# A change to a kernel

A Trainium2 kernel in Tile. Each change is traced through the code before it is run; then its result is given, and at the end why.

## The inputs

From the reference program:

~~~python
D_MODEL = 1024
BATCH = 1
SEQ = 512
DEPTH = 2
DEC_BATCH = 8
DEC_SEQ = 8
PAST_LEN = 4096
PAGE_SIZE = 128
D_INNER = 2 * D_MODEL
SSD_HEAD_DIM = 64
SSD_HEADS = D_INNER // SSD_HEAD_DIM
SSD_GROUPS = 8
SSD_HPG = SSD_HEADS // SSD_GROUPS
D_STATE = 128
CONV_W = 4
CONV_DIM = D_INNER + 2 * SSD_GROUPS * D_STATE
SSD_IN_DIM = D_INNER + CONV_DIM + SSD_HEADS
CHUNK = 128
POOL_WINDOWS = (2, 4, 8, 16)
N_POOL_GROUPS = len(POOL_WINDOWS)
D_POOL = D_MODEL
POOL_GROUP_DIM = D_POOL // N_POOL_GROUPS
MAX_WIN = max(POOL_WINDOWS)
D_FF = 2816
N_SSD_LAYERS = (DEPTH + 1) // 2
N_POOL_LAYERS = DEPTH // 2
EPS = 1e-6
kernel_name = 'ssd_pool_macaron_decode'
_drawn_inputs = setup_inputs
def setup_inputs(seed: int = 0) -> dict:
    key = jax.random.key(seed)
    ks = jax.random.split(key, 24)
    f32 = jnp.float32
    def nrm(k, shape, scale):
        return jax.random.normal(k, shape, f32) * scale
    dt0 = jnp.exp(jax.random.uniform(ks[13], (N_SSD_LAYERS, SSD_HEADS), f32, math.log(1e-3), math.log(0.1)))
    return {
        'x_prompt': nrm(ks[0], (BATCH, SEQ, D_MODEL), 1.0),
        'x_sample': nrm(ks[1], (DEC_BATCH, DEC_SEQ, D_MODEL), 1.0),
        'state_ssm': nrm(ks[2], (N_SSD_LAYERS, DEC_BATCH, SSD_HEADS, SSD_HEAD_DIM, D_STATE), 0.1),
        'state_conv': nrm(ks[3], (N_SSD_LAYERS, DEC_BATCH, CONV_W - 1, CONV_DIM), 1.0),
        'state_pool': nrm(ks[4], (N_POOL_LAYERS, DEC_BATCH, MAX_WIN - 1, D_POOL), 1.0),
        'ffn_norm': 1.0 + nrm(ks[5], (DEPTH, 2, D_MODEL), 0.02),
        'ffn_w_gate': nrm(ks[6], (DEPTH, 2, D_MODEL, D_FF), D_MODEL ** -0.5),
        'ffn_w_up': nrm(ks[7], (DEPTH, 2, D_MODEL, D_FF), D_MODEL ** -0.5),
        'ffn_w_down': nrm(ks[8], (DEPTH, 2, D_FF, D_MODEL), D_FF ** -0.5),
        'mix_norm': 1.0 + nrm(ks[9], (DEPTH, D_MODEL), 0.02),
        'ssd_w_in': nrm(ks[10], (N_SSD_LAYERS, D_MODEL, SSD_IN_DIM), D_MODEL ** -0.5),
        'ssd_conv_w': nrm(ks[11], (N_SSD_LAYERS, CONV_W, CONV_DIM), CONV_W ** -0.5),
        'ssd_conv_b': nrm(ks[12], (N_SSD_LAYERS, CONV_DIM), 0.02),
        'ssd_dt_bias': dt0 + jnp.log(-jnp.expm1(-dt0)),
        'ssd_a_log': jnp.log(jax.random.uniform(ks[14], (N_SSD_LAYERS, SSD_HEADS), f32, 1.0, 16.0)),
        'ssd_d': 1.0 + nrm(ks[15], (N_SSD_LAYERS, SSD_HEADS), 0.1),
        'ssd_norm': 1.0 + nrm(ks[16], (N_SSD_LAYERS, D_INNER), 0.02),
        'ssd_w_out': nrm(ks[17], (N_SSD_LAYERS, D_INNER, D_MODEL), D_INNER ** -0.5),
        'pool_w_in': nrm(ks[18], (N_POOL_LAYERS, D_MODEL, D_POOL), D_MODEL ** -0.5),
        'pool_w_group': nrm(ks[19], (N_POOL_LAYERS, N_POOL_GROUPS, POOL_GROUP_DIM, POOL_GROUP_DIM), POOL_GROUP_DIM ** -0.5),
        'pool_scale': 1.0 + nrm(ks[20], (N_POOL_LAYERS, D_POOL), 0.1),
        'pool_w_out': nrm(ks[21], (N_POOL_LAYERS, D_POOL, D_MODEL), D_POOL ** -0.5),
        'final_norm': 1.0 + nrm(ks[22], (D_MODEL,), 0.02),
    }
def setup_inputs(seed=0):
    import zlib
    import numpy as np
    out = dict(_drawn_inputs(seed))
    spreads = {}
    factors = {'ffn_norm': 3.669, 'ssd_norm': 11.97, 'final_norm': 7.942, 'pool_scale': 5.481}
    for name, (base, spread) in spreads.items():
        noise = np.random.default_rng([zlib.crc32(name.encode()), seed]).standard_normal(out[name].shape)
        drawn = base * np.exp(spread * noise) if base else spread * noise
        out[name] = __import__('jax').numpy.asarray(drawn.astype(out[name].dtype))
    for name, factor in factors.items():
        out[name] = (out[name] * factor).astype(out[name].dtype)
    return out
~~~

## The kernel

This version passes the check below. Parts that the changes do not touch are left out, as marked.

~~~python
from contextlib import ExitStack
import concourse.bass as bass
import concourse.tile as tile
from concourse import mybir
from concourse.masks import make_identity
from concourse._compat import with_exitstack
F32 = mybir.dt.float32
F32R = mybir.dt.float32r
AF = mybir.ActivationFunctionType
ALU = mybir.AluOpType
AX = mybir.AxisListType
PSUM = bass.MemoryType.PSUM
DRAM = bass.MemoryType.DRAM
P = 128
D = 1024
KD = D // P
SEQ = 512
NB = 8
NS = 8
T = SEQ + NB * NS
HALF = T // 2
TAIL = SEQ - HALF
EPS = 1e-6
DORD = (0, 4, 1, 5, 2, 6, 3, 7)
BLOCKS = [(c * P, P) for c in range(4)] + [(SEQ, NB * NS)]
D_FF = 2816
D_INNER = 2048
CONV_DIM = 4096
HEADS = 32
DT0 = D_INNER + CONV_DIM
# ... lines 31 to 38 left out
def bc(ap, n):
    return ap.unsqueeze(ap.ndim).broadcast_to(list(ap.shape) + [n])
@with_exitstack
def trunk(ctx, tc, x_prompt, x_sample, state_ssm, state_conv, state_pool,
# ... lines 43 to 47 left out
    V, S, G, PE = nc.vector, nc.scalar, nc.gpsimd, nc.tensor
    const = ctx.enter_context(tc.tile_pool(name="const", bufs=1))
    res = ctx.enter_context(tc.tile_pool(name="res", bufs=1))
# ... lines 51 to 53 left out
    dram = ctx.enter_context(tc.tile_pool(name="dram", bufs=1, space=DRAM))
    psum = {}
    def banks(n):
        if psum:
            psum["st"].close()
        st = psum["st"] = ExitStack()
        psum["acc"] = st.enter_context(tc.tile_pool(name="pa", bufs=n, space=PSUM, reuse_waits="tile"))
        psum["misc"] = st.enter_context(tc.tile_pool(name="pm", bufs=8 - 2 * n, space=PSUM, reuse_waits="tile"))
    def acc_tile():
        return psum["acc"].tile([P, 2, 512], F32, name="acc2")
    def misc():
        return psum["misc"].tile([P, 512], F32, name="misc")
    banks(3)
    def halves(ap):
        return ap.rearrange("p (h t) -> p h t", h=2)
    ident = const.tile([P, P], F32, name="ident")
# ... lines 70 to 74 left out
    rb = res.tile([P, T], F32, name="rb")
    rb2 = halves(rb)
    vec = {}
    xs = ExitStack()
    xin = xs.enter_context(tc.tile_pool(name="xin", bufs=1, side="right", reuse_waits="tile"))
# ... lines 80 to 83 left out
    for name, src in (("ffn", ffn_norm.rearrange("a b (t p) -> (a b t) p", p=P)),
                      ("mix", mix_norm.rearrange("a (t p) -> (a t) p", p=P)),
                      ("fin", final_norm.rearrange("(t p) -> t p", p=P)),
                      ("cb", ssd_conv_b.rearrange("a (t p) -> (a t) p", p=P)),
                      ("sn", ssd_norm.rearrange("a (t p) -> (a t) p", p=P)),
                      ("ps", pool_scale.rearrange("a (t p) -> (a t) p", p=P))):
# ... lines 90 to 95 left out
    for hf in (0, 1):
        cs = slice(hf * 512, hf * 512 + 512)
# ... lines 98 to 100 left out
        for o, src, m in ((cols, rows, n), (cw, rows2, P)):
# ... lines 102 to 112 left out
    def col(name, i):
        j = vec[name] + i
        return cols[:, j:j + 1]
# ... lines 116 to 123 left out
        pt = misc()
        for c, (t0, n) in enumerate(BLOCKS):
# ... lines 126 to 128 left out
        V.tensor_scalar(out=m[:, 0:4], in0=pt[:, 0:4], scalar1=1.0 / width, scalar2=EPS, op0=ALU.mult, op1=ALU.add)
        V.tensor_scalar(out=m[0:64, 4:5], in0=pt[0:64, 4:5], scalar1=1.0 / width, scalar2=EPS, op0=ALU.mult, op1=ALU.add)
        r = sm.tile([P, 5], F32, name="rr")
        V.reciprocal(out=r, in_=m)
        S.activation(out=r, in_=r, func=AF.Sqrt)
        t = sm.tile([P, 5], F32, name="rt")
        V.tensor_tensor(out=t, in0=r, in1=r, op=ALU.mult)
        V.tensor_tensor(out=t, in0=t, in1=m, op=ALU.mult)
        V.tensor_scalar(out=t, in0=t, scalar1=-0.5, scalar2=1.5, op0=ALU.mult, op1=ALU.add)
        V.tensor_tensor(out=r, in0=r, in1=t, op=ALU.mult)
        return r
    def rbcast(r):
        pt, pt2 = misc(), misc()
        for c, (t0, n) in enumerate(BLOCKS):
# ... lines 143 to 147 left out
        S.copy(out=rb[:, 0:SEQ], in_=r0)
        S.copy(out=rb[:, SEQ:T], in_=r1)
    def norm(pool, gname, g0):
        hhi = pool.tile([P, KD, T], F32R, name="hhi")
        hlo = pool.tile([P, KD, T], F32R, name="hlo")
        for d in DORD:
            S.activation(out=hhi[:, d], in_=x[:, d], func=AF.Identity, scale=col(gname, g0 + d))
            V.scalar_tensor_tensor(out=hlo[:, d], in0=x[:, d], scalar=col(gname, g0 + d), in1=hhi[:, d].bitcast(F32), op0=ALU.mult, op1=ALU.subtract)
        rnorm()
# ... lines 157 to 196 stand in the diff
        n = shape[0] * shape[1]
        v = rw[:, 0:n].rearrange("p (k f) -> p k f", f=shape[1])
        nc.sync.dma_start(out=v, in_=src)
        return v
    def unit(src, eng=None):
        kn = src.shape[1]
        v = load(src, src.shape[1:])
        bl = [block(v[:, k:min(k + 4, kn)], eng) for k in range(0, kn, 4)]
        return [(bl[k // 4][:, 0, k % 4], bl[k // 4][:, 1, k % 4]) for k in range(kn)]
    def mm(pt, w, ahi, alo, ks, k0=0):
        n, kn = 0, len(ks)
        for k in ks:
            for lt, a in ((w[k][0], ahi), (w[k][0], alo), (w[k][1], ahi)):
                for h in range(2):
                    PE.matmul(out=pt[:, h, 0:HALF], lhsT=lt, rhs=a[:, k0 + k, h * HALF:(h + 1) * HALF],
                              start=n == 0, stop=n == 3 * kn - 1)
                n += 1
    def prep(wp, mats, n):
        st = []
        for v in mats:
            blk = [v[:, 0:4, 0:P], v[:, 4:8, 0:P], v[:, 0:4, P:2 * P], v[:, 4:8, P:2 * P]]
# ... lines 218 to 224 stand in the diff
        for i in range(n):
# ... lines 226 to 232 stand in the diff
            pt = acc_tile()
            for m in range(2):
                wb = w[i, m] if (i, m) in w else block(st[m][i])
                n = 0
                for k in range(4):
                    for j, h in ((0, 0), (0, 1), (1, 0)):
                        PE.matmul(out=pt[:, m, 0:HALF], lhsT=wb[:, j, k], rhs=hh[k, h][:, slot], start=n == 0, stop=n == 11)
                        n += 1
            return pt[:, :, 0:HALF]
        def add(o, a, b, e=V):
            e.tensor_tensor(out=o, in0=a, in1=b, op=ALU.add)
        def scale(e, o, h):
            e.tensor_tensor(out=o, in0=o, in1=rb2[:, h:h + 1].broadcast_to(list(o.shape)), op=ALU.mult)
        S.copy(out=e1, in_=prod(0, 0))
        c11 = out[:, :, 0, 0]
        add(c11, prod(1, 1), e1)
        scale(V, c11, 0)
        S.copy(out=e4, in_=prod(2, 6))
        add(u2, prod(3, 4), e1)
        add(e4, e4, u2, G)
        add(t5, prod(4, 3), u2)
        p7 = prod(5, 5)
# ... lines 255 to 261 stand in the diff
        scale(V, c12, 1)
        done(0)
    def kview(w):
        return w.rearrange("(k p) f -> p k f", p=P)
    def split(hi, lo, src, eng=None):
        S.copy(out=hi, in_=src)
        (eng or V).tensor_tensor(out=lo, in0=src, in1=hi.bitcast(F32), op=ALU.subtract)
# ... lines 269 to 275 left out
    def down(dp, wv, k0, kn, acts, order, scale, last, out=None, lo_eng=None):
        order = [order[n:n + 4] for n in range(0, kn, 4)]
        for d in range(0, KD // 2):
            wb = []
            for ks in order:
                rw = dp.tile([P, 4, 2, P], F32, name="rd", bufs=2)
                a, n = min(ks), len(ks)
                for h in range(2):
                    nc.sync.dma_start(out=rw[:, 0:n, h], in_=wv[:, k0 + a:k0 + a + n, (d + 4 * h) * P:(d + 4 * h + 1) * P])
                wb.append([block(rw[:, 0:n, h], lo_eng, dp) for h in range(2)])
            for h in range(2):
                pd = acc_tile()
                n = 0
                for g, ks in enumerate(order):
                    w = wb[g][h]
                    for k in ks:
                        ghi, glo = acts[k]
                        for lt, a in ((w[:, 0, k - min(ks)], ghi), (w[:, 0, k - min(ks)], glo), (w[:, 1, k - min(ks)], ghi)):
                            for q in range(2):
                                PE.matmul(out=pd[:, q, 0:HALF], lhsT=lt, rhs=a[:, q * HALF:(q + 1) * HALF], start=n == 0, stop=n == 3 * kn - 1)
                            n += 1
                add_x(d + 4 * h, pd, scale, last)
# ... lines 298 to 304 stand in the diff
        pre = start(0, 3)
        tail()
        with ExitStack() as hs:
            hp = hs.enter_context(tc.tile_pool(name="h", bufs=1, side="right", reuse_waits="tile"))
# ... lines 309 to 316 stand in the diff
                    S.activation(out=aj, in_=aj, func=AF.Silu)
# ... lines 318 to 337 stand in the diff
        ystack = ExitStack()
# ... lines 339 to 349 stand in the diff
            tails = sc.tile([P, 32, 27], F32, name="tails")
            bmask = sc.tile([96, 4], F32, name="bmask")
# ... lines 352 to 470 stand in the diff
                G.tensor_copy(out=es[:, :, 0:3], in_=cst[:, ct].rearrange("p (b e) -> p b e", e=3))
                V.tensor_tensor(out=ext[:, 3:3 + HALF], in0=pt[:, 0, 0:HALF], in1=rb[:, 0:HALF], op=ALU.mult)
                V.tensor_tensor(out=ext[:, 3 + HALF:XS0], in0=pt[:, 1, 0:TAIL], in1=rb[:, HALF:SEQ], op=ALU.mult)
                V.tensor_tensor(out=es[:, :, 3:XST], in0=pt[:, 1, TAIL:HALF].rearrange("p (b e) -> p b e", e=NS),
                                in1=rb[:, SEQ:T].rearrange("p (b e) -> p b e", e=NS), op=ALU.mult)
                G.tensor_copy(out=tails[:, ct, 0:3], in_=ext[:, SEQ:SEQ + 3])
                G.tensor_copy(out=tails[:, ct, 3:27].rearrange("p (b e) -> p b e", e=3), in_=es[:, :, XST - 3:XST])
                a = wk.tile([P, XW], F32, name="cacc")
                n = XS0 + NB * XST - 3
                S.activation(out=a[:, 0:n], in_=ext[:, 0:n], func=AF.Identity, scale=cw[:, ct:ct + 1], bias=col("cb", ct))
# ... lines 481 to 489 stand in the diff
                for q in range(2):
                    PE.transpose(out=pt[0:96, q * P:(q + 1) * P], in_=s3[:, q].rearrange("p a s -> p (a s)"), identity=ident)
            def pair(g, j, bt, ctl, bnat, bblk, cbs, xst, zs, yt):
                h0 = 4 * g + 2 * j
                pr = 2 * g + j
# ... lines 495 to 522 left out
                pt2 = misc()
# ... lines 524 to 537 left out
                stp = misc()
                for c in range(4):
                    PE.matmul(out=stp[:, c * P:(c + 1) * P], lhsT=bnat[:, c], rhs=xw[:, c].rearrange("s h p -> s (h p)"), start=True, stop=True)
                ht = wk.tile([P, 4, P], F32, name="ht", bufs=1)
                V.tensor_copy(out=ht[:, 0], in_=stp[:, 0:P])
# ... lines 543 to 549 stand in the diff
                    PE.matmul(out=pu[:, (c - 1) * P:c * P], lhsT=ht[:, c - 1], rhs=ctl[:, c * P:(c + 1) * P], start=True, stop=True)
                for b in range(NB):
                    o = SEQ - P + b * NS
                    PE.matmul(out=pu[:, o:o + NS], lhsT=h0t[:, b], rhs=ctl[:, SEQ + b * NS:SEQ + (b + 1) * NS], start=True, stop=True)
                py = misc()
# ... lines 555 to 566 left out
                fin = wk.tile([P, P], F32, name="fin")
                S.copy(out=fin, in_=pt[:, 0:P])
                nc.sync.dma_start(out=ssm_p[0, 0, h0:h0 + 2].rearrange("h p n -> (h p) n"), in_=fin)
                for q in range(2):
                    pt = misc()
                    PE.matmul(out=pt, lhsT=xw3[:, q].rearrange("s h p -> s (h p)"), rhs=bblk[:, q].rearrange("s b n -> s (b n)"), start=True, stop=True)
                    for i in range(4):
# ... lines 574 to 579 stand in the diff
                    mm(pd, unit(wout[:, k0:k0 + kn, d * P:(d + 1) * P], G), ynhi, ynlo, range(kn), k0 % 4)
                    add_x(d, pd, 1.0, k0 + kn == 16)
            prev = None
            for g in range(8):
                if g % 2 == 0:
                    ynh = yp.tile([P, 4, T], F32R, name="ynhi")
                    ynl = yp.tile([P, 4, T], F32R, name="ynlo")
                bt = gp.tile([P, T], F32, name="bt")
# ... lines 588 to 593 stand in the diff
                bblk = gp.tile([96, 2, 4, P], F32R, name="bblk")
                cbs = gp.tile([P, T], F32, name="cbs")
                pt = misc()
                for c in range(4):
                    PE.transpose(out=pt[:, c * P:(c + 1) * P], in_=bt[:, c * P:(c + 1) * P], identity=ident)
# ... lines 599 to 609 left out
                S.copy(out=cbs[:, 0:SEQ], in_=pt)
                pt = misc()
                PE.matmul(out=pt[0:64, 0:64], lhsT=bt[:, SEQ:T], rhs=ctl[:, SEQ:T], start=True, stop=True)
                S.copy(out=cbs[0:64, SEQ:T], in_=pt[0:64, 0:64])
                ys = []
# ... lines 615 to 620 stand in the diff
                    S.activation(out=zs, in_=zs, func=AF.Silu)
                    yt = wk.tile([P, T], F32, name="yt")
                    pair(g, j, bt, ctl, bnat, bblk, cbs, xst, zs, yt)
                    ys.append(yt)
                gacc = wk.tile([P, T], F32, name="gacc", bufs=1)
# ... lines 626 to 630 left out
                for j in range(2):
                    for cs, r_ in zip((slice(0, SEQ), slice(SEQ, T)), rg):
                        V.scalar_tensor_tensor(out=ys[j][:, cs], in0=ys[j][:, cs], scalar=col("sn", 2 * g + j), in1=r_, op0=ALU.mult, op1=ALU.mult)
                    split(ynh[:, 2 * (g % 2) + j], ynl[:, 2 * (g % 2) + j], ys[j])
                if prev:
                    outproj(*prev)
# ... lines 637 to 653 stand in the diff
        return finish
    def pool(tail):
        win, wout = kview(pool_w_in[0]), kview(pool_w_out[0])
        mstack = ExitStack()
        mp = mstack.enter_context(tc.tile_pool(name="pm", bufs=1, side="right", reuse_waits="tile"))
        with ExitStack() as st:
            hp = st.enter_context(tc.tile_pool(name="h", bufs=1, side="right", reuse_waits="tile"))
            tail()
            pp = st.enter_context(tc.tile_pool(name="pl", bufs=1, reuse_waits="tile"))
            wk = st.enter_context(tc.tile_pool(name="plw", bufs=2, reuse_waits="tile"))
            hhi, hlo = norm(hp, "mix", KD)
# ... lines 665 to 687 left out
                    V.scalar_tensor_tensor(out=halves(mlo[:, f % 4]), in0=pt[:, :, 0:HALF], scalar=col("ps", f), in1=halves(mhi[:, f % 4].bitcast(F32)),
                                           op0=ALU.mult, op1=ALU.subtract)
            prev = []
            for gk in (3, 2, 1, 0):
# ... lines 692 to 694 left out
                for j in range(2):
# ... lines 696 to 715 left out
                    src, sh = u, 1
                    while sh < w:
                        s = wk.tile([P, UW], F32, name="ws")
                        V.tensor_tensor(out=s[:, 2 * sh - 1:n], in0=src[:, 2 * sh - 1:n], in1=src[:, sh - 1:n - sh], op=ALU.add)
                        src, sh = s, 2 * sh
# ... lines 721 to 734 left out
            for d in range(KD):
                pd = acc_tile()
# ... lines 737 to 750 left out
    def output():
        op = ost.enter_context(tc.tile_pool(name="out", bufs=1, side="right", reuse_waits="tile"))
        wk = ost.enter_context(tc.tile_pool(name="outw", bufs=2, side="right", reuse_waits="tile"))
        yn.append(op.tile([P, 5, D], F32, name="yn"))
        def put(d):
            xg = wk.tile([P, T], F32, name="xg")
            V.tensor_scalar(out=xg, in0=x[:, d], scalar1=col("fin", d), scalar2=None, op0=ALU.mult)
            pt, pt2 = misc(), misc()
# ... lines 759 to 764 left out
            if d == DORD[-1]:
                r = rnat(sqacc, D)
                for c, (t0, n) in enumerate(BLOCKS):
# ... lines 768 to 772 left out
                    dst = y_prompt[0, t0:t0 + n] if c < 4 else y_sample.rearrange("b s d -> (b s) d")
                    nc.sync.dma_start(out=dst, in_=y)
        return put
    dst, fst, pools = ffn_pools()
    fin = ffn(0, 0, pools, first)
    fst.close()
    def end():
        fin()
        dst.close()
        banks(2)
# ... lines 783 to 795 stand in the diff
    psum["st"].close()
_INS = ["x_prompt", "x_sample", "state_ssm", "state_conv", "state_pool",
        "ffn_norm", "ffn_w_gate", "ffn_w_up", "ffn_w_down", "mix_norm",
        "ssd_w_in", "ssd_conv_w", "ssd_conv_b", "ssd_dt_bias", "ssd_a_log", "ssd_d", "ssd_norm", "ssd_w_out",
# ... lines 800 to 802 left out
def kernel(**inputs):
# ... lines 804 to 808 left out
    for name in _INS:
        a = np.ascontiguousarray(inputs[name])
        arrays[f"in_{name}"] = a
        args.append(nc.dram_tensor(f"in_{name}", a.shape, mybir.dt.from_np(a.dtype), kind="ExternalInput").ap())
    for i, shape in enumerate(_OUTS):
        args.append(nc.dram_tensor(f"out_{i}", shape, F32, kind="ExternalOutput").ap())
# ... lines 815 to 818 left out
~~~

## The check

Each version is built for the chip and then run in the instruction-level simulator with its race detector on. The run must end, and the outputs must be finite and agree with the reference within bounds. A version can fail by a data race, a semaphore race, a deadlock, NaN or inf, wrong values, a read of memory that it has not written, or a refusal by the build. The simulator fills memory that was never written with NaN and refuses most reads of bytes that still belong to an earlier tile. Tile gives a tile its slot at its first write; tiles of one tag take their slots in the order in which the code first writes them, while other ready work may be reordered; a deadlock over slots is found when the kernel is built.

## Change 1, to the kernel above

~~~diff
--- before.py
+++ after.py
@@ -157,40 +157,49 @@
         return hhi, hlo
     def wnorm(pool, fp, gname, g0):
         hh = {}
-        for k, j in ((3, 0), (3, 1), (2, 1), (2, 0), (1, 1), (1, 0), (0, 1), (0, 0)):
+        for k, j in ((0, 0), (0, 1), (1, 0), (1, 1), (2, 0), (2, 1), (3, 0), (3, 1)):
             hh[k, j] = pool.tile([P, 7, HALF], F32R, name=f"wh{k}{j}")
+        def fused(o, xs, g, sub):
+            V.scalar_tensor_tensor(out=o, in0=xs, scalar=g, in1=sub, op0=ALU.mult, op1=ALU.subtract)
+        def direct(slot, d0, h):
+            for k in range(4):
+                xs, g = halves(x[:, d0 + k])[:, h], col(gname, g0 + d0 + k)
+                S.activation(out=hh[k, 0][:, slot], in_=xs, func=AF.Identity, scale=g)
+                fused(hh[k, 1][:, slot], xs, g, hh[k, 0][:, slot].bitcast(F32))
+        def mixed(slot, k):
+            hi = hh[k, 0][:, slot]
+            S.copy(out=hi, in_=t[k][slot])
+            (G if slot in (3, 5) and k < 3 else V).tensor_tensor(out=hh[k, 1][:, slot], in0=t[k][slot], in1=hi.bitcast(F32), op=ALU.subtract)
+        direct(0, 0, 0)
+        direct(1, 4, 0)
+        fo = fp.tile([P, 2, 2, 2, HALF], F32, name="fo")
+        ee = [fp.tile([P, 2, HALF], F32, name=n) for n in ("e1", "e4", "u2", "t5")]
+        t = []
         for k in range(4):
+            q = [fo[:, k, 0, 0], fo[:, k, 0, 1], fo[:, k, 1, 0], fo[:, k, 1, 1]] if k < 2 else [ee[2 * k - 4 + a][:, b] for a in range(2) for b in range(2)]
+            t.append(dict(zip((3, 4, 5, 6), q)))
+            x1, x2 = halves(x[:, k]), halves(x[:, 4 + k])
             g1, g2 = col(gname, g0 + k), col(gname, g0 + 4 + k)
-            x1, x2 = halves(x[:, k]), halves(x[:, 4 + k])
-            hi, lo = hh[k, 0], hh[k, 1]
-            sc = fp.tile([P, 2, 2, 2, HALF], F32, name="fo")
-            t, y1, y2 = sc[:, 0].rearrange("p a b t -> p (a b) t"), sc[:, 1, 0], sc[:, 1, 1]
-            def sub(e, a, b, src):
-                e.tensor_tensor(out=lo[:, a:b], in0=src, in1=hi[:, a:b].bitcast(F32), op=ALU.subtract)
-            E = V if k == 3 else G
-            S.activation(out=y1, in_=x1, func=AF.Identity, scale=g1)
-            S.copy(out=hi[:, 0], in_=y1[:, 0])
-            sub(V, 0, 1, y1[:, 0:1])
-            E.tensor_tensor(out=t[:, 0], in0=y1[:, 1], in1=y1[:, 0], op=ALU.subtract)
-            S.copy(out=hi[:, 3], in_=t[:, 0])
-            sub(V, 3, 4, t[:, 0:1])
-            S.activation(out=y2, in_=x2, func=AF.Identity, scale=g2)
-            E.tensor_tensor(out=t[:, 1], in0=y2[:, 1], in1=t[:, 0], op=ALU.subtract)
-            E.tensor_tensor(out=t[:, 3], in0=y2[:, 0], in1=t[:, 1], op=ALU.subtract)
-            S.copy(out=hi[:, 1:3], in_=y2)
-            sub(V, 1, 3, y2)
-            S.copy(out=hi[:, 6], in_=t[:, 3])
-            sub(V, 6, 7, t[:, 3:4])
-            E.tensor_tensor(out=t[:, 2], in0=y2[:, 1], in1=y1[:, 1], op=ALU.subtract)
-            S.copy(out=hi[:, 4:6], in_=t[:, 1:3])
-            sub(V, 4, 6, t[:, 1:3])
+            (G if k < 3 else V).tensor_tensor(out=t[k][3], in0=x1[:, 1], in1=x1[:, 0], op=ALU.subtract)
+            S.activation(out=t[k][3], in_=t[k][3], func=AF.Identity, scale=g1)
+            fused(t[k][4], x2[:, 1], g2, t[k][3])
+            fused(t[k][6], x2[:, 0], g2, t[k][4])
+            fused(t[k][5], x1[:, 0], g1, t[k][4])
+            mixed(6, k)
+        for slot in (4, 3, 5):
+            for k in range(4):
+                mixed(slot, k)
+        direct(2, 4, 1)
         rnorm()
         return hh
     def block(src, eng=None, pool=None):
         w = (pool or spl).tile([P, 2, 4, P], F32R, name="wb")
         k = src.shape[1]
-        S.copy(out=w[:, 0, 0:k], in_=src)
-        (eng or V).tensor_tensor(out=w[:, 1, 0:k], in0=src, in1=w[:, 0, 0:k].bitcast(F32), op=ALU.subtract)
+        hi, lo = w[:, 0, 0:k], w[:, 1, 0:k]
+        if src.ndim == 4:
+            hi, lo = [a.rearrange("p k (c f) -> p k c f", c=src.shape[2]) for a in (hi, lo)]
+        S.copy(out=hi, in_=src)
+        (eng or V).tensor_tensor(out=lo, in0=src, in1=hi.bitcast(F32), op=ALU.subtract)
         return w
     def load(src, shape):
         rw = raw.tile([P, 2048], F32, name="raw")
@@ -218,7 +227,7 @@
             s = [wp.tile([P, 4, P], F32, name="ws", bufs=6) for _ in range(4)]
             G.tensor_tensor(out=s[0], in0=blk[2], in1=blk[3], op=ALU.add)
             G.tensor_tensor(out=s[1], in0=s[0], in1=blk[0], op=ALU.subtract)
-            G.tensor_tensor(out=s[2], in0=blk[0], in1=blk[2], op=ALU.subtract)
+            G.tensor_tensor(out=s[2], in0=blk[2], in1=blk[0], op=ALU.subtract)
             G.tensor_tensor(out=s[3], in0=blk[1], in1=s[1], op=ALU.subtract)
             st.append([blk[0], blk[1], blk[3], s[1], s[0], s[2], s[3]])
         w = {}
@@ -226,7 +235,7 @@
             for m, src in enumerate(st):
                 w[i, m] = block(src[i])
         return st, w
-    def wino(wp, pre, out, hh, done):
+    def wino(wp, pre, out, hh, done, eng):
         st, w = pre
         e1, e4, u2, t5 = [wp.tile([P, 2, HALF], F32, name=n) for n in ("e1", "e4", "u2", "t5")]
         def prod(i, slot):
@@ -255,7 +264,7 @@
         add(out[:, :, 1, 0], p7, e4)
         add(out[:, :, 1, 1], p7, t5)
         for m in range(2):
-            G.tensor_tensor(out=out[:, m, 1], in0=out[:, m, 1], in1=rb2, op=ALU.mult)
+            eng.tensor_tensor(out=out[:, m, 1], in0=out[:, m, 1], in1=rb2, op=ALU.mult)
         done(1)
         c12 = out[:, :, 0, 1]
         add(c12, prod(6, 2), t5)
@@ -298,7 +307,7 @@
                 if out:
                     out(d + 4 * h)
     def ffn(i, s, pools, tail, out=None):
-        dp, fp = pools
+        gp, dp, fp = pools
         wg, wu, wd = kview(ffn_w_gate[i, s]), kview(ffn_w_up[i, s]), kview(ffn_w_down[i, s])
         def start(p, n):
             return prep(fp, [load(w[:, :, p * 256:(p + 1) * 256], (8, 256)) for w in (wg, wu)], n)
@@ -309,8 +318,8 @@
             hh = wnorm(hp, fp, "ffn", (2 * i + s) * KD)
             g = {}
             for p in range(11):
-                ghi = dp.tile([P, 2, T], F32R, name="ghi", bufs=3)
-                glo = dp.tile([P, 2, T], F32R, name="glo", bufs=3)
+                ghi = gp.tile([P, 2, T], F32R, name="ghi")
+                glo = gp.tile([P, 2, T], F32R, name="glo")
                 o = fp.tile([P, 2, 2, 2, HALF], F32, name="fo")
                 def gate(j):
                     aj, bj = o[:, 0, j].rearrange("p h t -> p (h t)"), o[:, 1, j].rearrange("p h t -> p (h t)")
@@ -318,20 +327,21 @@
                     V.tensor_tensor(out=bj, in0=bj, in1=aj, op=ALU.mult)
                     split(ghi[:, j], glo[:, j], bj)
                     g[2 * p + j] = ghi[:, j], glo[:, j]
-                wino(fp, pre or start(p, 0), o, hh, gate)
+                wino(fp, pre or start(p, 0), o, hh, gate, V if p == 10 else G)
                 pre = None
                 if p % 2 == 0 and 0 < p < 10:
                     k0 = 2 * p - 4
                     down(dp, wd, k0, 4, [g[k0 + k] for k in range(4)], (0, 1, 2, 3), 0.5, False, lo_eng=G)
         def finish():
             o = out() if out else None
-            down(dp, wd, 16, 6, [g[k] for k in range(16, 22)], (0, 1, 2, 3, 5, 4), 0.5, True, o, G)
+            down(dp, wd, 16, 6, [g[k] for k in range(16, 22)], (0, 1, 2, 3, 5, 4), 0.5, True, o)
         return finish
     def ffn_pools():
         dst, fst = ExitStack(), ExitStack()
+        gp = dst.enter_context(tc.tile_pool(name="ffg", bufs=3, reuse_waits="tile"))
         dp = dst.enter_context(tc.tile_pool(name="ffd", bufs=3, reuse_waits="tile"))
         fp = fst.enter_context(tc.tile_pool(name="ffn", bufs=1, reuse_waits="tile"))
-        return dst, fst, (dp, fp)
+        return dst, fst, (gp, dp, fp)
     def ssd(tail):
         win = kview(ssd_w_in[0])
         wout = kview(ssd_w_out[0])
@@ -339,11 +349,14 @@
         yp = ystack.enter_context(tc.tile_pool(name="sy", bufs=1, side="right", reuse_waits="tile"))
         with ExitStack() as st:
             hp = st.enter_context(tc.tile_pool(name="h", bufs=1, side="right", reuse_waits="tile"))
+            rw = load(win[:, :, DT0:DT0 + HEADS], (8, HEADS))
+            wdt = [block(rw[:, k:k + 4].unsqueeze(2).broadcast_to([P, 4, 4, HEADS])) for k in (0, 4)]
+            wconv = {ct: unit(win[:, :, D_INNER + ct * P:D_INNER + ct * P + P], G) for ct in (16, 24)}
             tail()
             hhi, hlo = norm(hp, "mix", 0)
             sc = st.enter_context(tc.tile_pool(name="sc", bufs=1, reuse_waits="tile"))
             anat = sc.tile([P, 5, 3, HEADS], F32, name="anat")
-            decb = sc.tile([P, HEADS, 4], F32, name="decb")
+            decb = sc.tile([P, 4, HEADS], F32, name="decb")
             decp = sc.tile([P, 16, NB], F32, name="decp")
             dskp = sc.tile([P, 16], F32, name="dskp")
             cst = sc.tile([P, 32, 24], F32, name="cst")
@@ -352,119 +365,21 @@
             wsn = sc.tile([96, 2, HEADS], F32, name="wsn")
             ad = dram.tile([HEADS, T], F32, name="ad")
             ed = dram.tile([HEADS, T], F32, name="ed")
-            dd = dram.tile([HEADS, 4], F32, name="dd")
+            dd = dram.tile([P, 1], F32, name="dd")
             G.memset(bmask, 1.0)
             for k in range(3):
                 bm = bmask[32 * k:32 * (k + 1)]
                 G.affine_select(out=bm, in_=bm, pattern=[[-NS, 4]], compare_op=ALU.is_ge, fill=0.0, base=0, channel_multiplier=1)
                 G.affine_select(out=bm, in_=bm, pattern=[[NS, 4]], compare_op=ALU.is_ge, fill=0.0, base=NS - 1, channel_multiplier=-1)
-            with tc.tile_pool(name="dt", bufs=1, reuse_waits="tile") as dp:
-                crow = dp.tile([24, CONV_DIM], F32, name="crow")
-                nc.sync.dma_start(out=crow, in_=state_conv[0].rearrange("b t c -> (b t) c"))
-                for q in range(2):
-                    pt = misc()
-                    for i in range(16):
-                        ct = q * 16 + i
-                        PE.transpose(out=pt[:, i * 24:(i + 1) * 24], in_=crow[:, ct * P:(ct + 1) * P], identity=ident[0:24, 0:24])
-                    S.copy(out=cst[:, q * 16:(q + 1) * 16], in_=pt[:, 0:384].rearrange("p (i t) -> p i t", t=24))
-                vrow = dp.tile([3, HEADS], F32, name="vrow")
-                nc.sync.dma_start(out=vrow[0:1], in_=ssd_dt_bias)
-                nc.sync.dma_start(out=vrow[1:2], in_=ssd_a_log)
-                nc.sync.dma_start(out=vrow[2:3], in_=ssd_d)
-                pt = misc()
-                PE.transpose(out=pt[0:HEADS, 0:3], in_=vrow, identity=ident[0:3, 0:3])
-                hv = dp.tile([HEADS, 3], F32, name="hv")
-                V.tensor_copy(out=hv, in_=pt[0:HEADS, 0:3])
-                aneg = dp.tile([HEADS, 1], F32, name="aneg")
-                S.activation(out=aneg, in_=hv[:, 1:2], func=AF.Exp)
-                V.tensor_scalar(out=aneg, in0=aneg, scalar1=-1.0, scalar2=None, op0=ALU.mult)
-                sel = dp.tile([HEADS, 2, 64], F32, name="sel")
-                s2 = dp.tile([HEADS, 2], F32, name="s2")
-                mh = dp.tile([HEADS, 16], F32, name="mh")
-                idh = ident[0:HEADS, 0:HEADS]
-                V.tensor_reduce(out=s2, in_=idh.rearrange("h (a b) -> h b a", b=2), axis=AX.X, op=ALU.add)
-                V.tensor_reduce(out=mh, in_=idh.rearrange("h (a b) -> h a b", b=2), axis=AX.X, op=ALU.add)
-                V.tensor_copy(out=sel, in_=bc(s2, 64))
-                hi = dp.tile([P, 8, P], F32R, name="dhi")
-                lo = dp.tile([P, 8, P], F32R, name="dlo")
-                G.memset(hi.bitcast(F32), 0.0)
-                G.memset(lo.bitcast(F32), 0.0)
-                rw = load(win[:, :, DT0:DT0 + HEADS], (8, HEADS))
-                S.copy(out=hi[:, :, 0:HEADS], in_=rw)
-                V.tensor_tensor(out=lo[:, :, 0:HEADS], in0=rw, in1=hi[:, :, 0:HEADS].bitcast(F32), op=ALU.subtract)
-                pt = acc_tile()
-                mm(pt, [(hi[:, k], lo[:, k]) for k in range(8)], hhi, hlo, range(8))
-                def t32(name):
-                    return dp.tile([HEADS, T], F32, name=name)
-                v, e, u, q = t32("v"), t32("e"), t32("u"), t32("q")
-                V.tensor_tensor(out=halves(v), in0=pt[0:HEADS, :, 0:HALF], in1=rb2[0:HEADS], op=ALU.mult)
-                V.tensor_scalar(out=v, in0=v, scalar1=hv[:, 0:1], scalar2=None, op0=ALU.add)
-                S.activation(out=e, in_=v, func=AF.Abs)
-                S.activation(out=e, in_=e, func=AF.Exp, scale=-1.0)
-                V.tensor_scalar(out=u, in0=e, scalar1=2.0, scalar2=None, op0=ALU.add)
-                V.reciprocal(out=u, in_=u)
-                V.tensor_tensor(out=u, in0=u, in1=e, op=ALU.mult)
-                V.tensor_tensor(out=e, in0=u, in1=u, op=ALU.mult)
-                V.tensor_scalar(out=q, in0=e, scalar1=1.0 / 17, scalar2=1.0 / 15, op0=ALU.mult, op1=ALU.add)
-                for k in (13, 11, 9, 7, 5, 3, 1):
-                    V.tensor_tensor(out=q, in0=q, in1=e, op=ALU.mult)
-                    V.tensor_scalar(out=q, in0=q, scalar1=1.0 / k, scalar2=None, op0=ALU.add)
-                V.scalar_tensor_tensor(out=q, in0=q, scalar=2.0, in1=u, op0=ALU.mult, op1=ALU.mult)
-                V.scalar_tensor_tensor(out=q, in0=v, scalar=0.0, in1=q, op0=ALU.max, op1=ALU.add)
-                V.tensor_scalar(out=v, in0=q, scalar1=aneg, scalar2=None, op0=ALU.mult)
-                G.memset(e, 1.0)
-                G.memset(e[:, 0:SEQ:P], 0.0)
-                G.memset(e[:, SEQ:T:NS], 0.0)
-                ac = t32("ac")
-                V.tensor_tensor_scan(out=ac, data0=e, data1=v, initial=0.0, op0=ALU.mult, op1=ALU.add)
-                nc.scalar.dma_start(out=ad, in_=ac)
-                wd = t32("wd")
-                acp = ac[:, 0:SEQ].rearrange("h (c l) -> h c l", l=P)
-                acs = ac[:, SEQ:T].rearrange("h (c l) -> h c l", l=NS)
-                for a, n, o in ((acp, P, 0), (acs, NS, SEQ)):
-                    w_ = wd[:, o:o + a.shape[1] * n].rearrange("h (c l) -> h c l", l=n)
-                    V.tensor_tensor(out=w_, in0=a[:, :, n - 1:n].broadcast_to(list(a.shape)), in1=a, op=ALU.subtract)
-                S.activation(out=wd, in_=wd, func=AF.Exp)
-                V.tensor_tensor(out=wd, in0=wd, in1=q, op=ALU.mult)
-                S.activation(out=e, in_=ac, func=AF.Exp)
-                nc.scalar.dma_start(out=ed, in_=e)
-                de = dp.tile([HEADS, 4], F32, name="de")
-                V.tensor_copy(out=de, in_=e[:, P - 1:SEQ:P])
-                nc.scalar.dma_start(out=dd, in_=de)
-                nc.scalar.dma_start(out=decb.rearrange("p h c -> p (h c)"),
-                                    in_=dd.rearrange("h c -> (h c)").unsqueeze(0).broadcast_to([P, HEADS * 4]))
-                rhs = dp.tile([HEADS, 16, NB], F32, name="rhs")
-                V.tensor_tensor(out=rhs, in0=e[:, SEQ + NS - 1:T:NS].unsqueeze(1).broadcast_to([HEADS, 16, NB]), in1=bc(mh, NB), op=ALU.mult)
-                V.tensor_scalar(out=mh, in0=mh, scalar1=hv[:, 2:3], scalar2=None, op0=ALU.mult)
-                pt = misc()
-                self_ = sel.rearrange("h a b -> h (a b)")
-                PE.matmul(out=pt[:, 0:P], lhsT=self_, rhs=rhs.rearrange("h a b -> h (a b)"), start=True, stop=True)
-                PE.matmul(out=pt[:, P:P + 16], lhsT=self_, rhs=mh, start=True, stop=True)
-                V.tensor_copy(out=decp, in_=pt[:, 0:P].rearrange("p (a b) -> p a b", b=NB))
-                V.tensor_copy(out=dskp, in_=pt[:, P:P + 16])
-                pt, wst = misc(), misc()
-                for i, src in enumerate((ac, q, wd)):
-                    for c, (t0, n) in enumerate(BLOCKS):
-                        o = (c * 3 + i) * HEADS
-                        PE.transpose(out=pt[0:n, o:o + HEADS], in_=src[:, t0:t0 + n], identity=idh)
-                w3 = dp.tile([HEADS, 2, 3, 32], F32, name="w3")
-                V.tensor_copy(out=w3, in_=wd[:, SEQ:T].rearrange("h (q s) -> h q s", q=2).unsqueeze(2).broadcast_to([HEADS, 2, 3, 32]))
-                for k in range(2):
-                    PE.transpose(out=wst[0:96, k * HEADS:(k + 1) * HEADS], in_=w3[:, k].rearrange("h a s -> h (a s)"), identity=idh)
-                V.tensor_copy(out=wsn, in_=wst[0:96, 0:2 * HEADS].rearrange("s (q h) -> s q h", q=2))
-                af = anat.rearrange("p c i h -> p (c i h)")
-                V.tensor_copy(out=af[:, 0:384], in_=pt[:, 0:384])
-                V.tensor_copy(out=af[0:64, 384:480], in_=pt[0:64, 384:480])
-                V.tensor_scalar(out=anat[:, 0:4, 0], in0=anat[:, 0:4, 0], scalar1=-1.0, scalar2=None, op0=ALU.mult)
-                V.tensor_scalar(out=anat[0:64, 4, 0], in0=anat[0:64, 4, 0], scalar1=-1.0, scalar2=None, op0=ALU.mult)
+            dp = st.enter_context(tc.tile_pool(name="dt", bufs=1, reuse_waits="tile"))
             gp = st.enter_context(tc.tile_pool(name="sg", bufs=1, reuse_waits="tile"))
             wk = st.enter_context(tc.tile_pool(name="swk", bufs=2, reuse_waits="tile"))
-            def proj(c0):
+            def proj(c0, w=None):
                 pt = acc_tile()
-                mm(pt, unit(win[:, :, c0:c0 + P], G), hhi, hlo, range(8))
+                mm(pt, w or unit(win[:, :, c0:c0 + P], G), hhi, hlo, DORD)
                 return pt
-            def conv(ct, dst):
-                pt = proj(D_INNER + ct * P)
+            def conv_in(ct):
+                pt = proj(D_INNER + ct * P, wconv.pop(ct, None))
                 ext = wk.tile([P, XW], F32, name="ext")
                 es = ext[:, XS0:XS0 + NB * XST].rearrange("p (b e) -> p b e", e=XST)
                 G.memset(ext[:, 0:3], 0.0)
@@ -481,9 +396,121 @@
                 for k in range(1, 4):
                     V.scalar_tensor_tensor(out=a[:, 0:n], in0=ext[:, k:k + n], scalar=cw[:, k * 32 + ct:k * 32 + ct + 1], in1=a[:, 0:n],
                                            op0=ALU.mult, op1=ALU.add)
+                return a
+            def conv(ct, dst):
+                a = pre.pop(ct, None) or conv_in(ct)
                 S.activation(out=dst[:, 0:SEQ], in_=a[:, 0:SEQ], func=AF.Silu)
                 S.activation(out=dst[:, SEQ:T].rearrange("p (b e) -> p b e", e=NS),
                              in_=a[:, XS0:XS0 + NB * XST].rearrange("p (b e) -> p b e", e=XST)[:, :, 0:NS], func=AF.Silu)
+            for q in range(4):
+                crow = dp.tile([27, 2, 512], F32, name="crow")
+                cf = crow[0:24].rearrange("t a b -> t (a b)")
+                nc.sync.dma_start(out=cf, in_=state_conv[0].rearrange("b t c -> (b t) c")[:, q * 1024:(q + 1) * 1024])
+                pt = misc()
+                for i in range(8):
+                    PE.transpose(out=pt[:, i * 24:(i + 1) * 24], in_=cf[:, i * P:(i + 1) * P], identity=ident[0:24, 0:24])
+                S.copy(out=cst[:, q * 8:(q + 1) * 8], in_=pt[:, 0:192].rearrange("p (i t) -> p i t", t=24))
+            pd = acc_tile()
+            mm(pd, [(wdt[k // 4][:, 0, k % 4], wdt[k // 4][:, 1, k % 4]) for k in range(8)], hhi, hlo, DORD)
+            vrow = dp.tile([3, 4, HEADS], F32, name="vrow")
+            for i, src in enumerate((ssd_dt_bias, ssd_a_log, ssd_d)):
+                nc.scalar.dma_start(out=vrow[i:i + 1], in_=src.unsqueeze(1).broadcast_to([1, 4, HEADS]))
+            pt = misc()
+            PE.transpose(out=pt[:, 0:3], in_=vrow.rearrange("i c h -> i (c h)"), identity=ident[0:3, 0:3])
+            hv = dp.tile([P, 3], F32, name="hv")
+            V.tensor_copy(out=hv, in_=pt[:, 0:3])
+            aneg = dp.tile([P, 1], F32, name="aneg")
+            S.activation(out=aneg, in_=hv[:, 1:2], func=AF.Exp)
+            V.tensor_scalar(out=aneg, in0=aneg, scalar1=-1.0, scalar2=None, op0=ALU.mult)
+            idh = dp.tile([64, HEADS], F32, name="idh")
+            V.tensor_reduce(out=idh, in_=ident[0:64, 0:64].rearrange("h (q j) -> h j q", q=2), axis=AX.X, op=ALU.add)
+            sel = dp.tile([64, 2, 64], F32, name="sel")
+            s2 = dp.tile([64, 2], F32, name="s2")
+            mh = dp.tile([64, 16], F32, name="mh")
+            V.tensor_reduce(out=s2, in_=idh.rearrange("h (a b) -> h b a", b=2), axis=AX.X, op=ALU.add)
+            V.tensor_reduce(out=mh, in_=idh.rearrange("h (a b) -> h a b", b=2), axis=AX.X, op=ALU.add)
+            V.tensor_copy(out=sel, in_=bc(s2, 64))
+            rhs = dp.tile([64, 16, NB], F32, name="rhs")
+            G.memset(rhs, 0.0)
+            LW = P + 32
+            def t128(name):
+                return dp.tile([P, LW], F32, name=name)
+            v, e, u, q = t128("v"), t128("e"), t128("u"), t128("q")
+            V.memset(v[64:P, P:LW], 0.0)
+            for c in range(4):
+                ps = slice(32 * c, 32 * c + 32)
+                for t0, n, o in ((c * P, P, 0), (SEQ + 32 * c, 32, P)):
+                    if t0 >= T:
+                        continue
+                    while n:
+                        h = t0 // HALF
+                        k = min(n, (h + 1) * HALF - t0)
+                        V.tensor_tensor(out=v[ps, o:o + k], in0=pd[ps, h, t0 - h * HALF:t0 - h * HALF + k], in1=rb[ps, t0:t0 + k], op=ALU.mult)
+                        t0, n, o = t0 + k, n - k, o + k
+            pre = {}
+            for ct in (16, 24):
+                pre[ct] = conv_in(ct)
+            V.tensor_scalar(out=v, in0=v, scalar1=hv[:, 0:1], scalar2=None, op0=ALU.add)
+            S.activation(out=e, in_=v, func=AF.Abs)
+            S.activation(out=e, in_=e, func=AF.Exp, scale=-1.0)
+            V.tensor_scalar(out=u, in0=e, scalar1=2.0, scalar2=None, op0=ALU.add)
+            V.reciprocal(out=u, in_=u)
+            V.tensor_tensor(out=u, in0=u, in1=e, op=ALU.mult)
+            V.tensor_tensor(out=e, in0=u, in1=u, op=ALU.mult)
+            V.tensor_scalar(out=q, in0=e, scalar1=1.0 / 17, scalar2=1.0 / 15, op0=ALU.mult, op1=ALU.add)
+            for k in (13, 11, 9, 7, 5, 3, 1):
+                V.tensor_tensor(out=q, in0=q, in1=e, op=ALU.mult)
+                V.tensor_scalar(out=q, in0=q, scalar1=1.0 / k, scalar2=None, op0=ALU.add)
+            V.scalar_tensor_tensor(out=q, in0=q, scalar=2.0, in1=u, op0=ALU.mult, op1=ALU.mult)
+            V.scalar_tensor_tensor(out=q, in0=v, scalar=0.0, in1=q, op0=ALU.max, op1=ALU.add)
+            V.tensor_scalar(out=v, in0=q, scalar1=aneg, scalar2=None, op0=ALU.mult)
+            G.memset(e, 1.0)
+            G.memset(e[:, 0:1], 0.0)
+            G.memset(e[:, P:LW:NS], 0.0)
+            ac = t128("ac")
+            V.tensor_tensor_scan(out=ac, data0=e, data1=v, initial=0.0, op0=ALU.mult, op1=ALU.add)
+            def spill(dst, src):
+                for c in range(4):
+                    nc.scalar.dma_start(out=dst[:, c * P:(c + 1) * P], in_=src[32 * c:32 * c + 32, 0:P])
+                for c in range(2):
+                    nc.scalar.dma_start(out=dst[:, SEQ + 32 * c:SEQ + 32 * c + 32], in_=src[32 * c:32 * c + 32, P:LW])
+            spill(ad, ac)
+            wd = t128("wd")
+            V.tensor_scalar(out=wd[:, 0:P], in0=ac[:, 0:P], scalar1=ac[:, P - 1:P], scalar2=-1.0, op0=ALU.subtract, op1=ALU.mult)
+            acs = ac[:, P:LW].rearrange("h (c l) -> h c l", l=NS)
+            V.tensor_tensor(out=wd[:, P:LW].rearrange("h (c l) -> h c l", l=NS), in0=acs[:, :, NS - 1:NS].broadcast_to(list(acs.shape)), in1=acs, op=ALU.subtract)
+            S.activation(out=wd, in_=wd, func=AF.Exp)
+            V.tensor_tensor(out=wd, in0=wd, in1=q, op=ALU.mult)
+            S.activation(out=e, in_=ac, func=AF.Exp)
+            spill(ed, e)
+            nc.scalar.dma_start(out=dd, in_=e[:, P - 1:P])
+            nc.scalar.dma_start(out=decb.rearrange("p c h -> p (c h)"), in_=dd.rearrange("a b -> b a").broadcast_to([P, P]))
+            for r in range(2):
+                ps = slice(32 * r, 32 * r + 32)
+                V.tensor_tensor(out=rhs[ps, :, 4 * r:4 * r + 4], in0=e[ps, P + NS - 1:LW:NS].unsqueeze(1).broadcast_to([32, 16, 4]), in1=bc(mh[ps], 4), op=ALU.mult)
+            V.tensor_scalar(out=mh[0:32], in0=mh[0:32], scalar1=hv[0:32, 2:3], scalar2=None, op0=ALU.mult)
+            pt = misc()
+            self_ = sel.rearrange("h a b -> h (a b)")
+            PE.matmul(out=pt[:, 0:P], lhsT=self_, rhs=rhs.rearrange("h a b -> h (a b)"), start=True, stop=True)
+            PE.matmul(out=pt[:, P:P + 16], lhsT=self_[0:32], rhs=mh[0:32], start=True, stop=True)
+            V.tensor_copy(out=decp, in_=pt[:, 0:P].rearrange("p (a b) -> p a b", b=NB))
+            V.tensor_copy(out=dskp, in_=pt[:, P:P + 16])
+            pt, pt2 = misc(), misc()
+            for i, src in enumerate((ac, q, wd)):
+                PE.transpose(out=pt[:, i * P:(i + 1) * P], in_=src[:, 0:P], identity=ident)
+                for r in range(2):
+                    ps = slice(32 * r, 32 * r + 32)
+                    PE.matmul(out=pt2[ps, i * HEADS:(i + 1) * HEADS], lhsT=src[ps, P:LW], rhs=ident[ps, ps], start=True, stop=True)
+            w3 = dp.tile([64, 3, 32], F32, name="w3")
+            V.tensor_copy(out=w3, in_=wd[0:64, P:LW].unsqueeze(1).broadcast_to([64, 3, 32]))
+            for r in range(2):
+                ps = slice(32 * r, 32 * r + 32)
+                PE.matmul(out=pt2[0:96, P + r * HEADS:P + (r + 1) * HEADS], lhsT=w3[ps].rearrange("h a s -> h (a s)"), rhs=ident[ps, ps], start=True, stop=True)
+            V.tensor_copy(out=wsn, in_=pt2[0:96, P:P + 64].rearrange("s (q h) -> s q h", q=2))
+            V.tensor_copy(out=anat[:, 0:4], in_=pt[:, 0:384].rearrange("p (i c h) -> p c i h", i=3, c=4))
+            V.tensor_copy(out=anat[0:64, 4], in_=pt2[0:64, 0:96].rearrange("p (i h) -> p i h", i=3))
+            V.tensor_scalar(out=anat[:, 0:4, 0], in0=anat[:, 0:4, 0], scalar1=-1.0, scalar2=None, op0=ALU.mult)
+            V.tensor_scalar(out=anat[0:64, 4, 0], in0=anat[0:64, 4, 0], scalar1=-1.0, scalar2=None, op0=ALU.mult)
             def stack(pt, src):
                 s3 = wk.tile([P, 2, 3, 32], F32, name="s3", bufs=1)
                 G.tensor_copy(out=s3, in_=src[:, SEQ:T].rearrange("p (q s) -> p q s", q=2).unsqueeze(2).broadcast_to([P, 2, 3, 32]))
@@ -543,7 +570,7 @@
                 for c in range(1, 4):
                     for h2 in range(2):
                         s_ = slice(64 * h2, 64 * h2 + 64)
-                        V.scalar_tensor_tensor(out=ht[:, c, s_], in0=ht[:, c - 1, s_], scalar=decb[:, h0 + h2, c:c + 1],
+                        V.scalar_tensor_tensor(out=ht[:, c, s_], in0=ht[:, c - 1, s_], scalar=decb[:, c, h0 + h2:h0 + h2 + 1],
                                                in1=stp[:, c * P + 64 * h2:c * P + 64 * h2 + 64], op0=ALU.mult, op1=ALU.add)
                 pu = misc()
                 for c in range(1, 4):
@@ -574,6 +601,17 @@
                         b = 4 * q + i
                         V.scalar_tensor_tensor(out=nat[:, b], in0=nat[:, b], scalar=decp[:, pr, b:b + 1], in1=pt[:, i * P:(i + 1) * P], op0=ALU.mult, op1=ALU.add)
                 nc.sync.dma_start(out=ssm_s[0, :, h0:h0 + 2].rearrange("b h p n -> (h p) b n"), in_=nat)
+            def conv_state(q):
+                ncv = dp.tile([27, 2, 512], F32, name="crow")
+                for a in range(2):
+                    pt = misc()
+                    for i in range(4):
+                        PE.transpose(out=pt[0:27, i * P:(i + 1) * P], in_=tails[:, 8 * q + 4 * a + i], identity=ident)
+                    S.copy(out=ncv[:, a], in_=pt[0:27])
+                cs = slice(q * 1024, (q + 1) * 1024)
+                nf = ncv.rearrange("t a b -> t (a b)")
+                nc.sync.dma_start(out=conv_p[0, 0, :, cs], in_=nf[0:3])
+                nc.sync.dma_start(out=conv_s[0].rearrange("b t c -> (b t) c")[:, cs], in_=nf[3:27])
             def outproj(k0, kn, ynhi, ynlo):
                 for d in range(KD):
                     pd = acc_tile()
@@ -588,6 +626,9 @@
                 ctl = gp.tile([P, T], F32, name="ctl")
                 conv(16 + g, bt)
                 conv(24 + g, ctl)
+                if g == 7:
+                    conv_state(2)
+                    conv_state(3)
                 bnat = gp.tile([P, 4, P], F32, name="bnat")
                 bns = gp.tile([96, 2, P], F32, name="bns")
                 bsp = gp.tile([96, 2, P], F32, name="bsp")
@@ -615,6 +656,8 @@
                 for j in range(2):
                     xst = wk.tile([P, T], F32, name="xst")
                     conv(2 * g + j, xst)
+                    if 2 * g + j in (9, 15):
+                        conv_state(g // 5)
                     pz = proj((2 * g + j) * P)
                     zs = wk.tile([P, T], F32, name="zs")
                     V.tensor_tensor(out=halves(zs), in0=pz[:, :, 0:HALF], in1=rb2, op=ALU.mult)
@@ -637,17 +680,6 @@
                     prev = None
                 if g % 2 or g == 6:
                     prev = (12, 2, ynh, ynl) if g == 6 else (14, 2, ynh, ynl) if g == 7 else (2 * g - 2, 4, ynh, ynl)
-            ncv = gp.tile([27, 4, 512], F32, name="ncv")
-            for q in range(8):
-                pt = misc()
-                for i in range(4):
-                    PE.transpose(out=pt[0:27, i * P:(i + 1) * P], in_=tails[:, 4 * q + i], identity=ident)
-                S.copy(out=ncv[:, q % 4], in_=pt[0:27])
-                if q % 4 == 3:
-                    cs = slice((q // 4) * 2048, (q // 4 + 1) * 2048)
-                    nf = ncv.rearrange("t a b -> t (a b)")
-                    nc.sync.dma_start(out=conv_p[0, 0, :, cs], in_=nf[0:3])
-                    nc.sync.dma_start(out=conv_s[0].rearrange("b t c -> (b t) c")[:, cs], in_=nf[3:27])
         def finish(dp):
             down(dp, wout, 14, 2, [(ynh[:, k], ynl[:, k]) for k in (2, 3)], (0, 1), 1.0, True)
             ystack.close()
@@ -783,13 +815,13 @@
     fin2 = ssd(end)
     banks(3)
     dst, fst, pools = ffn_pools()
-    fin = ffn(0, 1, pools, lambda: fin2(pools[0]))
+    fin = ffn(0, 1, pools, lambda: fin2(pools[1]))
     fin = ffn(1, 0, pools, fin)
     fst.close()
     fin2 = pool(end)
     banks(3)
     dst, fst, pools = ffn_pools()
-    ffn(1, 1, pools, lambda: fin2(pools[0]), output)()
+    ffn(1, 1, pools, lambda: fin2(pools[1]), output)()
     ost.close()
     fst.close()
     dst.close()
~~~

### Trace

1. Hunks in order.
- `wnorm`: new build of the 7 slots of `hh[k, j]`; scratch `t` lives in `fp` tags "fo", "e1", "e4", "u2", "t5"; slot 5 gets a new formula.
- `block`: accepts a 4-D `src`.
- `prep`: sign of `s[2]` flipped.
- `wino`: engine argument for the `rb2` multiply.
- `ffn`, `ffn_pools`: `ghi`/`glo` move to new pool "ffg", bufs=3; last `down` subtracts on V.
- `ssd` head: `wdt` (2 blocks) and `wconv` (2 units, 4 blocks) are written before `tail()`, tags "raw" and "wb" of `spl`.
- `decb` becomes [P, 4, HEADS], `dd` [P, 1]; pool "dt" stays open through the mixer.
- dt block rebuilt on 128 partitions (partition = 32·chunk + head), width LW = 160; PSUM tiles `pd`, `pt`, `pt2`.
- `pair` reads `decb[:, c, h]`.
- `conv_state(q)` reuses tag "crow"; the old `ncv` loop goes.
- `fin2(pools[1])`.

2. Does the `wnorm` algebra hold? With y1 = g1·x1 and y2 = g2·x2, the old slots were 0 = y1[0], 1 = y2[0], 2 = y2[1], 3 = y1[1]−y1[0], 4 = y2[1]−slot3, 6 = y2[0]−slot4, 5 = y2[1]−y1[1]. New: `direct(0,0,0)`, `direct(1,4,0)`, `direct(2,4,1)` and slots 3, 4, 6 agree. `fused(t[k][5], x1[:, 0], g1, t[k][4])` = y1[0] − y2[1] + y1[1] − y1[0] = y1[1] − y2[1], the old value negated. `prod(5, 5)` pairs slot 5 with `st[m][5]` = `s[2]`, also negated, so the product is unchanged.

3. Scratch tags. k = 0, 1 use the eight rows of `fo`; k = 2 uses `ee[0], ee[1]`, k = 3 `ee[2], ee[3]`. `prep` ran earlier and does not touch these tags. `wino` first writes `e1` after `wnorm`'s reads are issued, so bufs=1 releases in order.

4. `ghi` slots, bufs=3: `down` at p=2 frees p=0,1, at p=8 frees p=6,7, and `finish` reads p=8,9,10. Three live at most.

5. Six "wb" tiles held before `tail()`: enough slots? `spl`'s size is left out. `prep(…, n=3)` makes 3×2 = 6 blocks before a `tail()` in the passing code, so 6 slots likely exist. `tail` is `end`, whose `down` passes `dp` to `block`, so it takes none from `spl`. The next `spl` block (`conv(0, xst)`) comes after `mm(pd, …)` and `conv_in(16)`, `conv_in(24)` release theirs.

6. 4-D `block`: `src` is [P,4,4,32] with a zero step; `hi` is viewed `p k (c f)` with c=4. Output partition 32c+h is then head h for every c.

7. Filling `v`, HALF = 288. c=0: tokens 0–127, h=0; samples 512–543 at h=1, column 224. c=2: t0=256 gives k=32 from h=0, then 96 from h=1 columns 0–95; its sample t0=576 ≥ T is skipped. c=3: t0=384, h=1 columns 96–223. `V.memset(v[64:P, P:LW], 0.0)` covers the skipped corner. Every byte of `v` has a writer, and `pd[ps]` and `rb[ps]` start on the same partition.

8. `pre`: defined before the first `conv` call. Two "cacc" tiles are held and `wk` has bufs=2; `conv(16, bt)` and `conv(24, ctl)` consume them at g=0 before the third is written. `pre.pop(ct, None) or …` and `w or unit(…)` test a tile and a list. `cst` is written by the four "crow" trips (q·8…q·8+7) ahead of `conv_in`.

9. Scan, spill, decay. Resets at column 0 and at 128, 136, 144, 152 match chunk and batch starts. `spill` puts rows 32c…32c+31 into columns c·128 and samples into 512+32c, covering all 576. `dd[32c+h]` = e[·,127], broadcast into `decb` as (c h); `decb[:, c, h0+h2]` is the old `decb[:, h, c]`. `(ac − last)·(−1)` = last − ac, as before.

10. `decp`. `idh[h, j]` = 1 for j = h mod 32. `rhs` is zeroed, and r fills batch columns 4r…4r+3 from columns 135, 143, 151, 159. The K=64 matmul sums over both halves, the off-half terms being zero. Its neighbour, `lhsT=self_[0:32]`, writes the same bank from partition 0 also; both use the rows starting at 0, so they are not disjoint row tiles.

11. The writes into `pt2`, one `misc()` tile of [P, 512] fp32, which is one 2 KiB bank.
`PE.matmul(out=pt2[ps, i*HEADS:…], lhsT=src[ps, P:LW], rhs=ident[ps, ps])`: r=0 is row tile 0 writing quadrant 0; r=1 has operands from partition 32, row tile 32, writing quadrant 1. Same bank, different row tiles, back to back, though in different quadrants.
Then the `w3` pair:
- r=0: `lhsT=w3[0:32]`, K=32, M=96, out `pt2[0:96, 128:160]`, quadrants 0–2.
- r=1: `lhsT=w3[32:64]`, row tile 32, out `pt2[0:96, 160:192]`, quadrants 0–2.

Is anything between them? They are adjacent on TensorE, both depend only on the single `V.tensor_copy(out=w3, …)`, and their columns are disjoint, so no data dependency joins them. The Trainium skill, "TensorE: Matmul & The Clock Gate", says matmuls in distinct row groups run concurrently, a few ns apart; program order of start and end does not keep them from overlapping. The Trainium skill, "PSUM — Partial Sum Buffer", says different row tiles may not access one bank at the same time, that software must synchronise them, and that two such writes of one tiling mode into one bank × quadrant raise the collision error at 4 or more fp32 columns. These write 32 columns each. Tile gives two TensorE instructions queue order only, and both writes are in one tile. This is a bank conflict between row tiles.

12. Values there, apart from the conflict: `start=True` clears bits only and nothing accumulates; `pt2[0:64, 0:96]` and `pt2[0:96, 128:192]` are fully written before the copies into `anat[0:64, 4]` and `wsn`. `pt` columns are (i, c, h), matching the rearrange.

13. `conv_state`. ct=9 (g=4) gives q=0, needing tails 0–7, written. g=7 gives q=2, 3, needing 16–31, the last being ct 23 and 31 just computed. ct=15 gives 7//5 = 1, needing 8–15, complete. All four column ranges are stored; "crow" has one slot, used strictly in sequence.

14. Space. Pool "dt" now coexists with "sg" and "swk": "crow" 4096 B, six tiles of 640 B = 3840 B, `vrow`, `sel`, `rhs` 512 B each, `w3` 384 B, small ones under 400 B, about 10.2 KiB. `ncv` (8192 B) leaves "sg". Net growth is about 2 KiB; the total cannot be formed, since the other pools' lines are left out.

15. Weighing. Algebra, slot counts and first writes all close. The one fault that follows from printed lines is step 11: the two `w3` matmuls from row tiles 0 and 32 write the same bank and quadrants with nothing but queue order between them, on every schedule. A space refusal would come earlier but is only possible. The forecast is a PSUM bank conflict reported as a data race in the first `ssd` dt block.

Verdict before the run: it fails with a data race (chance of passing: 35 in 100).

### Result

The version failed with a data race.

~~~text
PsumBankConflict: PSUM bank conflict (core 0): PE WRITE(misc_5039) and the earlier PE WRITE(misc_5039) both use PSUM bank 5, partitions 0-31, and nothing orders them: the earlier instruction is PE instruction #3312 and engine PE is only synchronized with PE instructions through #3287. PSUM collision: two Tensor Engine matmuls from different row tiles (stationary operands at SBUF partitions 0 and 32, tiling mode 32x128) write the same PSUM bank quadrant (partitions 0-95 and 0-95) without ordering. The PE array runs different row tiles of one tiling mode concurrently; on trn2 this is NRT error 1004 (PSUM_COLLISION) at 4 or more fp32 columns per matmul and silently wrong sums at 1-2 columns.
Prior Instruction I-5051 :  PE Matmult wait:S[DVE_49]>=486 out=[dt.float32@misc_5039_set+128:[[512, 96], [1, 32]]] in=[dt.float32@ident_78_set:[[128, 32], [1, 32]], dt.float32@w3_5049_set:[[96, 32], [1, 96]]] start_tensor_calc=True stop_tensor_calc=True tile_size=(32, 128) tile_position=(0, 0) 
Current Instruction I-5052 :  PE Matmult out=[dt.float32@misc_5039_set+160:[[512, 96], [1, 32]]] in=[dt.float32@ident_78_set+4128:[[128, 32], [1, 32]], dt.float32@w3_5049_set+3072:[[96, 32], [1, 96]]] start_tensor_calc=True stop_tensor_calc=True tile_size=(32, 128) tile_position=(32, 0)  update:S[PE_49]+=11
~~~

## Trying a fix

Step 11 found this fault. `misc_5039` is its `pt2`; I-5051 and I-5052 are the r=0 and r=1 `w3` matmuls at columns 128 and 160, with operands at partitions 0 and 32. `tile_size=(32, 128)` with outputs on partitions 0-95 confirms the shared quadrants, and PE is synchronized only through #3287, short of #3312.

~~~diff
--- before.py
+++ after.py
@@ -504,7 +504,5 @@
             w3 = dp.tile([64, 3, 32], F32, name="w3")
             V.tensor_copy(out=w3, in_=wd[0:64, P:LW].unsqueeze(1).broadcast_to([64, 3, 32]))
-            for r in range(2):
-                ps = slice(32 * r, 32 * r + 32)
-                PE.matmul(out=pt2[0:96, P + r * HEADS:P + (r + 1) * HEADS], lhsT=w3[ps].rearrange("h a s -> h (a s)"), rhs=ident[ps, ps], start=True, stop=True)
+            PE.matmul(out=pt2[0:96, P:P + 64], lhsT=w3.rearrange("h a s -> h (a s)"), rhs=ident[0:64, 0:64], start=True, stop=True)
             V.tensor_copy(out=wsn, in_=pt2[0:96, P:P + 64].rearrange("s (q h) -> s q h", q=2))
             V.tensor_copy(out=anat[:, 0:4], in_=pt[:, 0:384].rearrange("p (i c h) -> p c i h", i=3, c=4))
~~~

One K=64 matmul against `ident[0:64, 0:64]` puts row 32q+h of `w3` in column 128+32q+h, the layout that the `wsn` copy reads. No second row tile then writes quadrants 0-2 in this pair, and no tile or slot is added. The six smaller writes to `pt2` keep separate quadrants within their mode. The remaining risk is a fault later in the mixer that this stop hid; the earlier steps found none. Chance of passing: 84 in 100.

The patched version passed the check.

The run confirms that the single K=64 matmul clears the bank conflict and that no second fault was hidden behind it; the patched version was not run on a chip. It cures the fault: one row tile writes quadrants 0–2. Only the possible overlap of the two `w3` products is given up. The `src[ps, P:LW]` loop still sends row tiles 0 and 32 into one bank, in different quadrants, and is the other place to check.

## Why change 1 failed

The rule that decides the case is in the Trainium skill, "PSUM — Partial Sum Buffer": software must order two TensorE writes from different row tiles of one tiling mode into one bank × quadrant, disjoint columns or not. Before the change, `w3` had 32 partitions and both transposes read it from partition 0, so one row tile wrote both. A chip is harmed too: at 32 fp32 columns, above the threshold of 4, the page gives error 1004.

The trace in hindsight. Step 11 decided it, by naming the `w3` pair and its two row tiles. One figure in step 14 is off: its listed sizes sum to at most 10,256 B, about 10.0 KiB and not 10.2, which leaves its net growth of about 2 KiB standing. Step 5 rested on left-out lines (the size of `spl`), and step 14 left the space total open; the first run reached the simulator, so the build accepted both slots and space. Step 11 noted the earlier `src[ps, P:LW]` pair as different quadrants of one bank. Both runs went past it without a report, and the patched version keeps it. The same page also quotes a vendor guide that forbids two row tiles in one bank at once, without a limit to one quadrant, so a clean check alone does not prove that loop safe on a chip.

To carry over. When a change adds matmuls whose operands are sliced at partitions 0, 32, … and whose outputs go into one PSUM tile, check whether two row tiles of one tiling mode write the same bank and quadrant; disjoint columns and TensorE queue order do not separate them.
